# Layer of dilated window attention and gated linear recurrence with norms

A Trainium2 kernel in Tile, and a series of changes to it. Each change is traced through the code, then its result is given.

The kernel projects 4096 rows through eight weight groups, each fp32 operand being split into a rounded `hi` part and a remainder `lo` so that TensorE sums three products. The first phase fills the DRAM tiles `qk_d`, `v_d` and `sg_d` for three attention groups, and the fourth group follows in a second loop. From then on attention runs as a generator that `take` resumes by a cost budget: `score` contracts `Q1`, `Q2` and `K1`, `flip` transposes the weights, `weigh` applies the values, and `finish` merges dilations 16, 4 and 1. The recurrent heads run chunk by chunk in `hgrn_block`, each chunk in one PSUM bank `p`, with `att` holding the masked scores. Dependencies between tiles order the engines and DMAs, and `after` fixes the order of accumulation groups that share a bank.

## The inputs

The reference program's inputs, by name, type and shape:

~~~text
x: float32 [1, 4096, 1024]
positions: int32 [1, 4096]
w_in: float32 [1, 1024, 4096]
w_out: float32 [1, 1024, 1024]
mix_norm_w: float32 [1, 1024]
attn_out_norm_w: float32 [1, 512]
hgrn_out_norm_w: float32 [1, 512]
hgrn_lb_raw: float32 [2, 512]
final_norm_w: float32 [1024]
~~~

## The kernel

This version passes the check below.

~~~python
from contextlib import ExitStack
import numpy as np
import concourse.bacc as bacc
import concourse.bass as bass
import concourse.tile as tile
from concourse import mybir
from concourse._compat import with_exitstack
from concourse.bass_utils import run_bass_kernel_spmd
F32 = mybir.dt.float32
F32R = mybir.dt.float32r
I32 = mybir.dt.int32
U8 = mybir.dt.uint8
AF = mybir.ActivationFunctionType
ALU = mybir.AluOpType
AX = mybir.AxisListType
PSUM = bass.MemoryType.PSUM
DRAM = bass.MemoryType.DRAM
S = 4096
D = 1024
NB = 32
KT = 8
NH = 8
EPS = 1e-6
NEG = -1e30
TWO_PI = 6.283185307179586
C1 = 6.28125
C2 = float(np.float32(1.9353071795e-03))
C3 = TWO_PI - C1 - C2
MAGIC = 12582912.0
BIG = 1.0e19
ORDER = ["A0", "A1", "A2", "A3", "H0", "H1", "H2", "H3"]
def cols(t, r, d, j, n, p=slice(None)):
    a = r + d * 128 * j
    return t[p, a : a + d * (128 * n - 1) + 1 : d]
@with_exitstack
def layer(ctx: ExitStack, tc: tile.TileContext, x, xT, xP, pos, w_in, w_out, nw, anw, hnw, lbraw, fnw,
          ident_in, mask_in, trih_in, invf_in, out):
    nc = tc.nc
    V, A, G, T = nc.vector, nc.scalar, nc.gpsimd, nc.tensor
    dma = nc.sync.dma_start
    const = ctx.enter_context(tc.tile_pool(name="const", bufs=1))
    dram = ctx.enter_context(tc.tile_pool(name="scratch", bufs=1, space=DRAM))
    ps_p = ctx.enter_context(tc.tile_pool(name="ps_p", bufs=2, space=PSUM))
    ps_t = ctx.enter_context(tc.tile_pool(name="ps_t", bufs=3, space=PSUM))
    ps_o = ctx.enter_context(tc.tile_pool(name="ps_o", bufs=1, space=PSUM))
    ps_h = ctx.enter_context(tc.tile_pool(name="ps_h", bufs=1, space=PSUM))
    qk_d = [dram.tile([128, 4, S], F32, name=f"qk_d{p}") for p in range(4)]
    v_d = [dram.tile([S, 2, 128], F32, name=f"v_d{p}") for p in range(4)]
    sg_d = dram.tile([S, 512], F32, name="sg_d")
    y_d = dram.tile([S, D], F32, name="y_d")
    ml_d = dram.tile([NH, 2, 2, S], F32, name="ml_d")
    omlb_d = dram.tile([1, 512], F32, name="omlb_d")
    rstd_d = dram.tile([1, S], F32, name="rstd_d")
    ident = const.tile([128, 128], F32, name="ident")
    mask = const.tile([128, 256], F32, name="mask")
    trih = const.tile([128, 128], F32, name="trih")
    caus = const.tile([128, 128], U8, name="caus")
    nwt = const.tile([128, KT], F32, name="nwt")
    nnwt = const.tile([128, KT], F32, name="nnwt")
    mid = ExitStack()
    wp = mid.enter_context(tc.tile_pool(name="wp", bufs=8))
    xp = mid.enter_context(tc.tile_pool(name="xp", bufs=2))
    one = ExitStack()
    p1p = one.enter_context(tc.tile_pool(name="p1p", bufs=4))
    rcos = const.tile([128, NB, 8], F32, name="rcos")
    rsin = const.tile([128, NB, 8], F32, name="rsin")
    ssq = const.tile([128, NB], F32, name="ssq")
    rstd = const.tile([128, NB], F32, name="rstd")
    nrstd = const.tile([128, NB], F32, name="nrstd")
    dma(nwt, nw)
    V.tensor_scalar(nnwt, nwt, -1.0, None, op0=ALU.mult)
    def rotary_tables():
        su = p1p
        pt = su.tile([128, NB], I32, name="pt", bufs=1)
        pf = su.tile([128, NB], F32, name="pf", bufs=1)
        inv = su.tile([128, 8], F32, name="inv", bufs=1)
        dma(pt, pos)
        dma(inv, invf_in)
        V.tensor_copy(pf, pt)
        ang = su.tile([128, NB, 8], F32, name="ang", bufs=1)
        kk = su.tile([128, NB, 8], F32, name="kk", bufs=1)
        wrap = su.tile([128, NB, 8], F32, name="wrap", bufs=1)
        G.tensor_tensor(ang, pf.unsqueeze(2).to_broadcast([128, NB, 8]), inv.unsqueeze(1).to_broadcast([128, NB, 8]),
                        op=ALU.mult)
        G.tensor_scalar(kk, ang, 1.0 / TWO_PI, MAGIC, op0=ALU.mult, op1=ALU.add)
        G.tensor_scalar(kk, kk, MAGIC, None, op0=ALU.subtract)
        for c in (C1, C2, C3):
            V.scalar_tensor_tensor(ang, kk, -c, ang, op0=ALU.mult, op1=ALU.add)
        lim = 3.1415925
        G.tensor_scalar(kk, ang, TWO_PI / 4, None, op0=ALU.add)
        G.tensor_scalar(wrap, kk, TWO_PI / 2, -TWO_PI, op0=ALU.is_gt, op1=ALU.mult)
        G.tensor_tensor(kk, kk, wrap, op=ALU.add)
        for t in (ang, kk):
            G.tensor_scalar(t, t, lim, -lim, op0=ALU.min, op1=ALU.max)
        A.activation(rsin, ang, AF.Sin)
        A.activation(rcos, kk, AF.Sin)
    def constants():
        for t, src in ((ident, ident_in), (mask, mask_in), (trih, trih_in)):
            dma(t, src)
        V.tensor_scalar(caus, trih, 0.0, None, op0=ALU.is_gt)
    def lower_bounds():
        lb = p1p.tile([4, 2, 128], F32, name="lb", bufs=1)
        mx = p1p.tile([4, 128], F32, name="lbm", bufs=1)
        dma(lb, lbraw.rearrange("t (h e) -> h t e", h=4))
        V.tensor_max(mx, lb[:, 0], lb[:, 1])
        for t in range(2):
            V.tensor_sub(lb[:, t], lb[:, t], mx)
        A.activation(lb, lb, AF.Exp)
        V.tensor_add(mx, lb[:, 0], lb[:, 1])
        V.reciprocal(mx, mx)
        V.tensor_mul(mx, mx, lb[:, 1])
        dma(omlb_d.rearrange("o (h e) -> (o h) e", h=4), mx)
    def rsqrt(pool, u, n, scale, eps, tag):
        m = pool.tile([128, n], F32, name=tag + "m")
        V.tensor_scalar(m, u, scale, eps, op0=ALU.mult, op1=ALU.add)
        r = pool.tile([128, n], F32, name=tag + "r")
        A.activation(r, m, AF.Ln)
        A.activation(r, r, AF.Exp, scale=-0.5)
        q = pool.tile([128, n], F32, name=tag + "q")
        V.tensor_mul(q, r, r)
        V.tensor_mul(q, q, m)
        V.tensor_scalar(q, q, -0.5, 1.5, op0=ALU.mult, op1=ALU.add)
        V.tensor_mul(r, r, q)
        return r
    def after(i, j):
        tc.add_manual_dep(i.ins, j.ins.name, mybir.DependencyInfo(mybir.DependencyClass.NoSync, mybir.DependencyReason.DATA),
                          reason="order of accumulation groups in a bank")
    def fetch_w(g, k, rp, tag, bufs):
        raw = rp.tile([128, 512], F32, name=tag, bufs=bufs)
        dma(raw, w_in[g, k])
        return raw
    def load_w(g, wp, n, rp, tag, bufs, raws=()):
        for k in range(KT):
            raw = raws[k] if k < len(raws) else fetch_w(g, k, rp, tag, bufs)
            hi = wp.tile([128, 512], F32R, name="whi", bufs=n)
            lo = wp.tile([128, 512], F32R, name="wlo", bufs=n)
            if ORDER[g][0] == "H":
                parts = ((slice(0, 128), nnwt), (slice(128, 512), nwt))
            else:
                parts = ((slice(0, 512), nwt),)
            for c, s in parts:
                if ORDER[g][0] == "H":
                    V.tensor_scalar(hi[:, c], raw[:, c], s[:, k : k + 1], None, op0=ALU.mult)
                else:
                    A.activation(hi[:, c], raw[:, c], AF.Copy, scale=s[:, k : k + 1])
                V.scalar_tensor_tensor(lo[:, c], raw[:, c], s[:, k : k + 1], hi[:, c].bitcast(F32),
                                       op0=ALU.mult, op1=ALU.subtract)
            yield hi, lo
    def load_x(b, lo_eng):
        res = []
        with tc.high_priority():
            for h in range(2):
                raw = xp.tile([128, 512], F32, name="raw", bufs=3)
                dma(raw, xT[b, :, h * 512 : (h + 1) * 512])
                hi = xp.tile([128, 512], F32R, name="xhi", bufs=4)
                lo = xp.tile([128, 512], F32R, name="xlo", bufs=4)
                A.activation(hi, raw, AF.Copy)
                lo_eng.tensor_tensor(lo, raw, hi.bitcast(F32), op=ALU.subtract)
                res.append((hi, lo))
        return res
    def project(X, W):
        ps = ps_p.tile([128, 512], F32, name="proj")
        for k in range(KT):
            hi, lo = X[k // 4]
            c = slice((k % 4) * 128, (k % 4 + 1) * 128)
            whi, wlo = W[k]
            T.matmul(ps, hi[:, c], whi, start=(k == 0), stop=False)
            T.matmul(ps, hi[:, c], wlo, start=False, stop=False)
            T.matmul(ps, lo[:, c], whi, start=False, stop=(k == KT - 1))
        return ps
    def load_pair(t):
        res = []
        with tc.high_priority():
            for q in range(4):
                raw = xp.tile([128, 512], F32, name="raw", bufs=3)
                dma(raw, xP[t, :, q * 512 : (q + 1) * 512])
                hi = xp.tile([128, 512], F32R, name="xhi", bufs=4)
                lo = xp.tile([128, 512], F32R, name="xlo", bufs=4)
                A.activation(hi, raw, AF.Copy)
                G.tensor_tensor(lo, raw, hi.bitcast(F32), op=ALU.subtract)
                res.append((hi, lo))
        return res
    def accumulate(groups):
        first = None
        for k in range(KT):
            for g, (o, pairs) in enumerate(groups):
                for n, (l, r) in enumerate(pairs(k)):
                    m = T.matmul(o, l, r, start=first is None, stop=(k == KT - 1 and g == len(groups) - 1 and n == 2))
                    if first is None:
                        first = m
                    elif k == 0 and n == 0:
                        after(m, first)
    def project_T(X, W):
        ps = ps_p.tile([128, 512], F32, name="proj")
        def pairs(c):
            def f(k):
                xs = slice(k % 2 * 256, k % 2 * 256 + 256)
                (xh, xl), (wh, wl) = X[k // 2], W[k]
                return (wh[:, c], xh[:, xs]), (wh[:, c], xl[:, xs]), (wl[:, c], xh[:, xs])
            return f
        accumulate([(ps[:, 256 * n : 256 * (n + 1)], pairs(slice(128 * n, 128 * (n + 1)))) for n in range(2)])
        return ps
    def project_N(X, W):
        ps = ps_p.tile([128, 512], F32, name="proj")
        def pairs(n):
            def f(k):
                a = k % 2 * 256 + n * 128
                xs, c = slice(a, a + 128), slice(256, 512)
                (xh, xl), (wh, wl) = X[k // 2], W[k]
                return (xh[:, xs], wh[:, c]), (xh[:, xs], wl[:, c]), (xl[:, xs], wh[:, c])
            return f
        accumulate([(ps[:, 256 * n : 256 * (n + 1)], pairs(n)) for n in range(2)])
        return ps
    def row_sums(b):
        s2 = p1p.tile([128, 2], F32, name="s2")
        for h in range(2):
            xr = xp.tile([128, 512], F32, name="raw", bufs=3)
            dma(xr, x[b * 128 : (b + 1) * 128, h * 512 : (h + 1) * 512])
            A.activation(xr, xr, AF.Square, accum_out=s2[:, h : h + 1])
        V.tensor_add(ssq[:, b : b + 1], s2[:, 0:1], s2[:, 1:2])
    def row_stats(b):
        r = rsqrt(p1p, ssq[:, b : b + 1], 1, 1.0 / D, EPS, "rs")
        V.tensor_copy(rstd[:, b : b + 1], r)
        V.tensor_scalar(nrstd[:, b : b + 1], r, -1.0, None, op0=ALU.mult)
    def sigm(e):
        V.tensor_scalar(e, e, BIG, 1.0, op0=ALU.min, op1=ALU.add)
        A.activation(e, e, AF.Ln)
        A.activation(e, e, AF.Exp, scale=-1.0)
    def attn_rows(pool, p, b, ps, gv, pt_):
        bs = slice(b * 128, (b + 1) * 128)
        rt = pool.tile([128, 512], F32, name="rt")
        A.activation(rt, ps, AF.Copy, scale=rstd[:, b : b + 1])
        t2 = pool.tile([128, 4, 16], F32, name="rot")
        c = rt[:, 0:256].rearrange("p (q e) -> p q e", q=4)
        sn = rsin[:, b : b + 1, :].to_broadcast([128, 4, 8])
        V.scalar_tensor_tensor(t2[:, :, 0:8], c[:, :, 8:16], -1.0, sn, op0=ALU.mult, op1=ALU.mult)
        V.tensor_mul(t2[:, :, 8:16], c[:, :, 0:8], sn)
        c4 = c[:, :, 0:16].rearrange("p q (h e) -> p q h e", h=2)
        V.tensor_mul(c4, c4, rcos[:, b : b + 1, :].unsqueeze(1).to_broadcast([128, 4, 2, 8]))
        V.tensor_add(c[:, :, 0:16], c[:, :, 0:16], t2)
        hl = pool.tile([128, 2, 128], F32R, name="hl")
        rv = rt[:, 256:384].rearrange("p (q e) -> p q e", q=2)
        V.tensor_copy(hl[:, :, 0:64], rv)
        G.tensor_tensor(hl[:, :, 64:128], rv, hl[:, :, 0:64].bitcast(F32), op=ALU.subtract)
        dma(v_d[p][bs], hl.bitcast(F32))
        for q in range(2):
            T.transpose(pt_[:, q * 128 : (q + 1) * 128], rt[:, q * 128 : (q + 1) * 128], ident)
        st = pool.tile([128, 4, 128], F32R, name="stk")
        sf = st.rearrange("p n c -> p (n c)")
        A.activation(sf[:, 0:256], pt_, AF.Copy)
        V.tensor_sub(sf[:, 256:512], pt_, sf[:, 0:256].bitcast(F32))
        dma(qk_d[p][:, :, bs], st.bitcast(F32))
        e = pool.tile([128, 128], F32, name="sg")
        A.activation(e, rt[:, 384:512], AF.Exp, scale=-1.0)
        sigm(e)
        V.tensor_mul(e, e, rt[:, 384:512])
        V.tensor_mul(e, e, gv)
        dma(sg_d[bs, p * 128 : (p + 1) * 128], e)
    hst = {}
    def load_vec(pool, name):
        p = int(name[1])
        c = slice(p * 128, (p + 1) * 128)
        v0 = pool.tile([128, 128], F32, name="gv0" + name[0], bufs=3 if name[0] == "A" else 2)
        dma(v0, (anw if name[0] == "A" else hnw)[:, c].partition_broadcast(128))
        if name[0] == "A":
            return v0
        v1 = pool.tile([128, 2], F32, name="gv1", bufs=2)
        dma(v1[:, 0:1], omlb_d[:, c].rearrange("o c -> c o"))
        V.tensor_scalar(v1[:, 1:2], v1[:, 0:1], -1.0, None, op0=ALU.mult)
        return v0, v1
    def hgrn_gates(t, ps):
        omlb, nomlb = hvec[1][:, 0:1], hvec[1][:, 1:2]
        rb = hp.tile([128, 256], F32, name="hrb", bufs=2)
        dma(rb, rstd_d[:, t * 256 : (t + 1) * 256].partition_broadcast(128))
        z = hp.tile([128, 2, 256], F32, name="hz", bufs=1)
        e = hp.tile([128, 2, 256], F32, name="he", bufs=1)
        V.tensor_tensor(z, ps.rearrange("p (a c) -> p a c", a=2), rb.unsqueeze(1).to_broadcast([128, 2, 256]), op=ALU.mult)
        A.activation(e, z, AF.Exp, scale=-1.0)
        sigm(e)
        G.tensor_tensor(z[:, 1], z[:, 1], e[:, 1], op=ALU.mult)
        cum = hp.tile([128, 256], F32, name="hcum", bufs=1)
        A.activation(cum, e[:, 0], AF.Ln, scale=nomlb, bias=1.0)
        V.tensor_tensor_scan(cum, keep, cum, 0.0, op0=ALU.mult, op1=ALU.add)
        half = hp.tile([128, 2], F32, name="hhalf", bufs=1)
        V.tensor_scalar(half, cum[:, 127:256:128], 0.5, None, op0=ALU.mult)
        for n in range(2):
            c = slice(128 * n, 128 * (n + 1))
            V.tensor_scalar(cum[:, c], cum[:, c], half[:, n : n + 1], None, op0=ALU.subtract)
        ea = hp.tile([128, 256], F32, name="hea", bufs=2)
        A.activation(ea, cum, AF.Exp)
        A.activation(cum, cum, AF.Exp, scale=-1.0)
        qd = hp.tile([128, 256], F32, name="hqd", bufs=2)
        G.tensor_tensor(qd, z[:, 1], ea, op=ALU.mult)
        kd = hp.tile([128, 256], F32, name="hkd", bufs=2)
        V.scalar_tensor_tensor(kd, e[:, 0], omlb, cum, op0=ALU.mult, op1=ALU.mult)
        return qd, kd, ea
    def hgrn_values(t, ps):
        n0 = 2 * t % 4
        if n0 == 0:
            hst["gv"] = hp.tile([128, 4, 256], F32, name="hgv", bufs=2)
            hst["ss"] = hp.tile([128, 4], F32, name="hss", bufs=2)
        gv = hst["gv"][:, n0 : n0 + 2]
        for n in range(2):
            b = 2 * t + n
            A.activation(gv[:, n], ps[:, 256 * n : 256 * (n + 1)], AF.Copy, scale=rstd[:, b : b + 1])
        e = hp.tile([128, 2, 128], F32, name="heg", bufs=1)
        A.activation(e, gv[:, :, 0:128], AF.Exp, scale=-1.0)
        sigm(e)
        G.tensor_tensor(gv[:, :, 0:128], gv[:, :, 0:128], e, op=ALU.mult)
        G.tensor_tensor(gv[:, :, 0:128], gv[:, :, 0:128], hvec[0].unsqueeze(1).to_broadcast([128, 2, 128]), op=ALU.mult)
    def hgrn_block(hh, b, qd, kd, g):
        st = hst
        vo = st["gv"][:, b % 4, 128:256]
        p = ps_h.tile([128, 512], F32, name=f"hp{b % 2 + 1}")
        T.matmul(p[0:64, 0:128], kd[:, 0:64], qd, start=True, stop=True)
        T.matmul(p[64:128, 64:128], kd[:, 64:128], qd[:, 64:128], start=True, stop=True)
        T.transpose(p[:, 384:512], kd, ident)
        k = hp.tile([128, 128], F32, name="hk", bufs=2)
        A.activation(k, p[:, 384:512], AF.Copy)
        att = atts[b % 2]
        V.copy_predicated(att[0:64, :], caus[0:64, :], p[0:64, 0:128])
        V.copy_predicated(att[64:128, 64:128], caus[64:128, 64:128], p[64:128, 64:128])
        kv = T.matmul(p[:, 128:256], k, vo, start=True, stop=True)
        po = p[:, 256:384]
        o1 = T.matmul(po, att, vo, start=True, stop=(b == 0))
        after(o1, kv)
        if b > 0:
            sp = hp.tile([128, 128], F32, name="hs", bufs=2)
            V.tensor_scalar(sp, st["R"], st["g"], g, op0=ALU.mult, op1=ALU.mult)
            T.matmul(po, qd, sp, start=False, stop=True)
        R = hp.tile([128, 128], F32, name="hR", bufs=2)
        if b > 0:
            V.tensor_add(R, p[:, 128:256], sp)
        else:
            V.tensor_copy(R, p[:, 128:256])
        st["R"], st["g"] = R, g
        A.activation(vo, po, AF.Copy)
        sq = hp.tile([128, 128], F32, name="hsq", bufs=1)
        A.activation(sq, vo, AF.Square, accum_out=st["ss"][:, b % 4 : b % 4 + 1])
        if b % 4 == 3:
            r = rsqrt(hp, st["ss"], 4, 1.0 / 128, EPS, "hr")
            gv = st["gv"]
            for i in range(4):
                V.scalar_tensor_tensor(gv[:, i, 128:256], gv[:, i, 128:256], r[:, i : i + 1], gv[:, i, 0:128],
                                       op0=ALU.mult, op1=ALU.mult)
            b0 = b - 3
            dma(y_d[b0 * 128 : (b0 + 4) * 128, 512 + hh * 128 : 512 + (hh + 1) * 128].rearrange("(i p) c -> p i c", p=128),
                gv[:, :, 128:256])
    def load_q2(h, c0, n):
        cs = slice(c0, c0 + n)
        o = 64 * (h % 2)
        dma(Q2[o : o + 64, cs].bitcast(F32), qk_d[h // 2][o : o + 64, 2, cs])
    def load_qk(h, c0, n):
        cs = slice(c0, c0 + n)
        qk = qk_d[h // 2][64 * (h % 2) : 64 * (h % 2) + 64]
        o = 64 * (h % 2)
        dma(K1[o : o + 64, cs].bitcast(F32), qk[:, 1, cs])
        dma(K1[64 - o : 128 - o, cs].bitcast(F32), qk[:, 3, cs])
        dma(Q1[0:64, cs].bitcast(F32), qk[:, 0, cs])
        dma(Q1[64:128, cs].bitcast(F32), qk[:, 0, cs])
    def score(h, d, r, j0, ml, loc):
        e0 = 64 * (h % 2)
        es = slice(e0, e0 + 64)
        ps = ps_t.tile([128, 512], F32, name="att")
        pt = tp.tile([128, 512], F32, name="pt", bufs=5)
        off = 0
        parts = []
        for j in (j0, j0 + 1):
            nk = 2 if j else 1
            o = ps[:, off : off + 128 * nk]
            ks = (r, d, j - nk + 1, nk)
            T.matmul(o, cols(Q1, r, d, j, 1), cols(K1, *ks), start=True, stop=False)
            T.matmul(o, cols(Q2, r, d, j, 1, es), cols(K1, *ks, es), start=False, stop=True)
            parts.append((j, nk, o, off))
            off += 128 * nk
        for j, nk, o, off in parts:
            if d == 1:
                m, l = ml[:, 0, j, 2:3], ml[:, 1, j, 2:3]
            else:
                c = j * d + r
                m, l = ml[:, 0, c : c + 1], ml[:, 1, c : c + 1]
            p_ = pt[:, off : off + 128 * nk]
            V.tensor_tensor_reduce(out=p_, in0=o, in1=mask[:, 256 - 128 * nk : 256], scale=-0.125, scalar=3e38,
                                   op0=ALU.add, op1=ALU.min, accum_out=m)
            A.activation(p_, p_, AF.Exp, scale=-1.0, bias=m, accum_out=l)
            for k in range(nk):
                loc[(j - nk + 1 + k, j)] = pt[:, off + 128 * k : off + 128 * (k + 1)]
    def flip(d, j0, nb, loc):
        units = [(k, q) for k in (j0, j0 + 1) for q in (k, k + 1) if q < nb]
        w = 128 * len(units)
        ps = ps_t.tile([128, 512], F32, name="att")
        for n, u in enumerate(units):
            T.transpose(ps[:, n * 128 : (n + 1) * 128], loc[u], ident)
        ph = tp.tile([128, 512], F32R, name="ph", bufs=4)
        pl = tp.tile([128, 512], F32R, name="pl", bufs=4)
        A.activation(ph[:, :w], ps[:, :w], AF.Copy)
        V.tensor_sub(pl[:, :w], ps[:, :w], ph[:, :w].bitcast(F32))
        return {u: (ph, pl, n * 128) for n, u in enumerate(units)}
    def weigh(seq, out):
        po = ps_o.tile([128, 512], F32, name="po")
        steps = [(v, pp[:, o : o + 128 * n], c, n) for (v, (ph, pl, o), c, n) in seq for pp in (ph, pl)]
        for s, (v, rh, c, n) in enumerate(steps):
            T.matmul(po[:, 128 * c : 128 * (c + n)], v, rh, start=(s == 0), stop=(s == len(steps) - 1))
        return po
    def other(po, o, c=slice(0, 512)):
        t = tp.tile([128, 512], F32, name="pot", bufs=2)
        A.activation(t[o : o + 64, c], po[64 - o : 128 - o, c], AF.Copy)
        return t[o : o + 64, c]
    def exchange(h, di, ml, nat):
        d = (16, 4)[di]
        md = ml_d[h, di]
        for q in range(2):
            dma(md[q].rearrange("(b i r) -> i b r", i=128, r=d), ml[:, q, :].rearrange("i (b r) -> i b r", r=d))
        mr = tp.tile([32, 2, 128], F32, name="mr", bufs=1)
        dma(mr, md.rearrange("q (b i) -> b q i", i=128))
        return mr
    def arrive(di, mr, nat):
        ps = ps_t.tile([128, 2, 32], F32, name="att")
        for q in range(2):
            T.transpose(ps[:, q], mr[:, q], ident[0:32, 0:32])
        V.tensor_copy(nat[:, :, :, di], ps)
    def head(h):
        p, i = h // 2, h % 2
        nat = tp.tile([128, 2, NB, 3], F32, name="nat", bufs=2)
        pend = []
        for di, d in enumerate((16, 4, 1)):
            nb = NB // d
            sv = v_d[p].rearrange("(j p r) q c -> p r j q c", p=128, r=d)
            ml = nat if d == 1 else tp.tile([128, 2, NB], F32, name="ml", bufs=2)
            loc = {}
            ready = []
            for r in range(d):
                loc[r] = {}
                for j in range(0, nb, 2):
                    ready.append(("s", r, j))
            flips = [(r, j, min(j + 2, nb - 2)) for r in range(d) for j in range(0, nb, 2)]
            fl, carry, grp = {}, None, []
            vh = None
            for n in range(len(ready) + 2):
                if n < len(ready):
                    _, r, j = ready[n]
                    score(h, d, r, j, ml, loc[r])
                    yield 1.0
                done = n - 2
                while flips and flips[0][0] * (nb // 2) + flips[0][2] // 2 <= done:
                    r, j, _ = flips.pop(0)
                    first = (j % 4 == 0) if d != 16 else (r % 2 == 0)
                    if first:
                        vh = tp.tile([128, 4, 128], F32R, name="vh", bufs=3)
                        if d == 16:
                            for n2 in range(2):
                                dma(vh[:, 2 * n2 : 2 * n2 + 2].bitcast(F32), sv[:, r + n2, :, i, :])
                        else:
                            dma(vh.bitcast(F32), sv[:, r, j : j + 4, i, :])
                        fl = {}
                    f = flip(d, j, nb, loc[r])
                    fl.update({(r,) + u: x for u, x in f.items()})
                    yield 1.0
                    if first:
                        continue
                    if d == 16:
                        r0 = r - 1
                        seq = [(vh[:, 2 * n2], fl[(r0 + n2, 0, 0)], 2 * n2, 2) for n2 in range(2)]
                        seq += [(vh[:, 2 * n2 + 1], fl[(r0 + n2, 1, 1)], 2 * n2 + 1, 1) for n2 in range(2)]
                        po = weigh(seq, None)
                        pv = po.rearrange("p (r u) -> p r u", r=2)
                        V.tensor_tensor(OA[0:64].rearrange("p (u r) -> p r u", r=16)[:, r0 : r0 + 2, :],
                                        pv[0:64], other(po, 0).rearrange("p (r u) -> p r u", r=2), op=ALU.add)
                        yield 1.0
                        continue
                    j0 = j - 2
                    if j0 == 0:
                        carry = None
                    seq = [(vh[:, n2], fl[(r, j0 + n2, j0 + n2)], n2, 2) for n2 in (0, 2, 1)]
                    seq.append((vh[:, 3], fl[(r, j0 + 3, j0 + 3)], 3, 1))
                    if carry is not None:
                        seq.append(carry + (0, 1))
                    po = weigh(seq, None)
                    if j0 + 4 < nb:
                        carry = (vh[:, 3], fl[(r, j0 + 3, j0 + 4)])
                    if d == 4:
                        V.tensor_tensor(cols(OA, r, 4, j0, 4, slice(64, 128)), po[64:128], other(po, 64), op=ALU.add)
                        yield 1.0
                        continue
                    g = j0 // 4
                    if g % 2 == 0:
                        o1 = tp.tile([128, 512], F32, name="o1", bufs=2)
                    c1 = slice(256 * (g % 2), 256 * (g % 2 + 1))
                    for e, c in ((0, slice(0, 256)), (64, slice(256, 512))):
                        V.tensor_tensor(o1[e : e + 64, c1], po[e : e + 64, c], other(po, e, c), op=ALU.add)
                    if h + 1 < NH and g:
                        load_qk(h + 1, 512 * (g - 1), 512)
                        if g == 7:
                            load_qk(h + 1, 512 * g, 512)
                    yield 1.0
                    if g % 2:
                        yield from finish(h, 4 * (g - 1), o1, nat)
                if di and n == 3:
                    arrive(di - 1, pend.pop(), nat)
                if d == 4 and h + 1 < NH and n % 4 == 3:
                    load_q2(h + 1, 1024 * (n // 4), 1024)
            if d != 1:
                pend.append(exchange(h, di, ml, nat))
    def finish(h, b0, o1, nat):
        bs = slice(b0 * 128, (b0 + 8) * 128)
        sg = tp.tile([128, 8, 64], F32, name="sgt", bufs=1)
        dma(sg, sg_d[bs, 64 * h : 64 * h + 64].rearrange("(i p) c -> p i c", p=128))
        nm, ls = nat[:, 0, b0 : b0 + 8], nat[:, 1, b0 : b0 + 8]
        top = tp.tile([128, 8], F32, name="top", bufs=1)
        V.tensor_reduce(top, nm, axis=AX.X, op=ALU.min)
        wt = tp.tile([128, 8, 3], F32, name="wt", bufs=1)
        V.tensor_sub(wt, top.unsqueeze(2).to_broadcast([128, 8, 3]), nm)
        A.activation(wt, wt, AF.Exp)
        dw = tp.tile([128, 8, 3], F32, name="dw", bufs=1)
        V.tensor_mul(dw, wt, ls)
        den = tp.tile([128, 8], F32, name="den", bufs=1)
        V.reduce_sum(den, dw, axis=AX.X)
        V.tensor_mul(den, den, den)
        pr = tp.tile([128, 8, 3, 64], F32, name="pr", bufs=1)
        for u in range(4):
            ps = ps_t.tile([128, 2, 3, 64], F32, name="att")
            b = u // 2 * 4 + u % 2
            for n in range(2):
                c = slice((b0 + b + 2 * n) * 128, (b0 + b + 2 * n + 1) * 128)
                T.transpose(ps[:, n, 0:2].rearrange("p a b -> p (a b)"), OA[:, c], ident)
            T.transpose(ps[:, :, 2], o1[:, u * 128 : (u + 1) * 128], ident)
            bs2 = slice(b, b + 3, 2)
            V.tensor_tensor(pr[:, bs2], ps, wt[:, bs2].unsqueeze(3).to_broadcast([128, 2, 3, 64]), op=ALU.mult)
            yield 1.0
        num = tp.tile([128, 8, 64], F32, name="num", bufs=1)
        G.tensor_tensor(num, pr[:, :, 0], pr[:, :, 1], op=ALU.add)
        G.tensor_tensor(num, num, pr[:, :, 2], op=ALU.add)
        sq = pr[:, :, 0]
        A.activation(sq, num, AF.Square)
        ss = tp.tile([128, 8], F32, name="nss", bufs=1)
        V.reduce_sum(ss, sq, axis=AX.X)
        V.scalar_tensor_tensor(ss, den, 64 * EPS, ss, op0=ALU.mult, op1=ALU.add)
        r = rsqrt(tp, ss, 8, 1.0 / 64, 0.0, "nr")
        G.tensor_tensor(num, num, r.unsqueeze(2).to_broadcast([128, 8, 64]), op=ALU.mult)
        G.tensor_tensor(num, num, sg, op=ALU.mult)
        dma(y_d[bs, 64 * h : 64 * h + 64].rearrange("(i p) c -> p i c", p=128), num)
        yield 0.5
    HEAD_COST = 48 * 2 + 24 + 4 * 4.5
    def attention():
        load_q2(0, 0, S)
        for c0 in range(0, S, 1024):
            load_qk(0, c0, 1024)
        for h in range(NH):
            yield from head(h)
    def take(budget):
        while budget > 0 and queue:
            c = next(queue[0], None)
            if c is None:
                queue.pop(0)
            else:
                budget -= c
        return budget
    w1 = one.enter_context(tc.tile_pool(name="w1", bufs=8))
    W4 = [[], [], []]
    for n, t in enumerate(load_w(0, wp, 8, p1p, "wraw", 4)):
        W4[0].append(t)
        if n == 0:
            X = load_x(0, G)
            rotary_tables()
    ps0 = project(X, W4[0])
    row_sums(0)
    X1 = load_x(1, V)
    raws = [fetch_w(1, k, p1p, "wraw", 4) for k in range(4)]
    constants()
    gv = [load_vec(p1p, n) for n in ORDER[:3]]
    tc.strict_bb_all_engine_barrier()
    A.preload_act_table_set("natural_log_exp_and_others")
    def rows(g, b, ps):
        attn_rows(p1p, g, b, ps, gv[g], ps_t.tile([128, 256], F32, name="att"))
    with tc.high_priority():
        row_stats(0)
    rows(0, 0, ps0)
    for g in range(3):
        if g:
            W4[g] = list(load_w(g, w1, 16, p1p, "wraw", 4, raws if g == 1 else ()))
            rows(g, 0, project(X, W4[g]))
        ps0 = project(X1, W4[g])
        if g == 0:
            row_sums(1)
            row_stats(1)
        rows(g, 1, ps0)
    X = load_x(2, G)
    for b in range(2, NB):
        row_sums(b)
        row_stats(b)
        Xn = load_x(b + 1, G) if b + 1 < NB else None
        for g in range(3):
            rows(g, b, project(X, W4[g]))
        X = Xn
        if b == 5:
            lower_bounds()
    one.close()
    two = ExitStack()
    big = two.enter_context(tc.tile_pool(name="big", bufs=1))
    tp = two.enter_context(tc.tile_pool(name="tp", bufs=2))
    Q1 = big.tile([128, S], F32R, name="Q1")
    K1 = big.tile([128, S], F32R, name="K1")
    Q2 = big.tile([128, S], F32R, name="Q2")
    OA = big.tile([128, S], F32, name="OA")
    queue = [attention()]
    rate = NH * HEAD_COST / (5 * NB + 4.0)
    left = 0.0
    W = list(load_w(3, wp, 8, xp, "raw", 3))
    X = load_x(0, G)
    with tc.tile_pool(name="p1b", bufs=2) as p1b:
        pr_ = ps_h.tile([128, 512], F32, name="hp1")
        T.transpose(pr_[0:32, 0:128], rstd, ident)
        rr = p1b.tile([32, 128], F32, name="rr", bufs=1)
        V.tensor_copy(rr, pr_[0:32, 0:128])
        dma(rstd_d.rearrange("o (b p) -> (o b) p", p=128), rr)
        gv3 = load_vec(p1b, ORDER[3])
        for b in range(NB):
            Xn = load_x(b + 1, G) if b + 1 < NB else None
            attn_rows(p1b, 3, b, project(X, W), gv3, ps_h.tile([128, 256], F32, name="hp1"))
            X = Xn
            left = take(left + rate)
    three = ExitStack()
    hp = three.enter_context(tc.tile_pool(name="hp", bufs=1))
    atts = []
    for i in range(2):
        t = hp.tile([128, 128], F32, name=f"att{i}", bufs=1)
        V.memset(t, 0.0)
        atts.append(t)
    keep = hp.tile([128, 256], F32, name="keep", bufs=1)
    V.memset(keep, 1.0)
    V.memset(keep[:, 0:256:128], 0.0)
    W = list(load_w(4, wp, 8, xp, "raw", 3))
    X = load_pair(0)
    for g in range(4, 8):
        hvec = load_vec(hp, ORDER[g])
        for t in range(NB // 2):
            qd, kd, ea = hgrn_gates(t, project_T(X, W))
            hgrn_values(t, project_N(X, W))
            if (g, t) != (7, NB // 2 - 1):
                X = load_pair((t + 1) % (NB // 2))
            for n in range(2):
                c = slice(128 * n, 128 * (n + 1))
                hgrn_block(g - 4, 2 * t + n, qd[:, c], kd[:, c], ea[:, 128 * n + 127 : 128 * n + 128])
                left = take(left + rate)
        if g < 7:
            W = list(load_w(g + 1, wp, 8, xp, "raw", 3))
    def fetch_wo(n, k, rp, tag, bufs):
        raw = rp.tile([128, 512], F32, name=tag, bufs=bufs)
        dma(raw, w_out[k * 128 : (k + 1) * 128, n * 512 : (n + 1) * 512])
        return raw
    def split_wo(raw, hi, lo):
        A.activation(hi, raw, AF.Copy)
        V.tensor_sub(lo, raw, hi.bitcast(F32))
        return hi, lo
    def load_y(b):
        res = []
        for hf in range(2):
            yt = xp.tile([128, 512], F32, name="raw", bufs=3)
            dma(yt, y_d[b * 128 : (b + 1) * 128, hf * 512 : (hf + 1) * 512])
            pt_ = ps_h.tile([128, 512], F32, name=f"hp{hf + 1}")
            for k in range(4):
                c = slice(k * 128, (k + 1) * 128)
                T.transpose(pt_[:, c], yt[:, c], ident)
            hi = xp.tile([128, 512], F32R, name="xhi", bufs=4)
            lo = xp.tile([128, 512], F32R, name="xlo", bufs=4)
            A.activation(hi, pt_, AF.Copy)
            V.tensor_sub(lo, pt_, hi.bitcast(F32))
            res.append((hi, lo))
        return res
    WO = [[], []]
    for k in range(KT):
        raw = fetch_wo(0, k, xp, "raw", 3)
        WO[0].append(split_wo(raw, wp.tile([128, 512], F32R, name="whi", bufs=8), wp.tile([128, 512], F32R, name="wlo", bufs=8)))
    three.close()
    fp = two.enter_context(tc.tile_pool(name="fp", bufs=2))
    raws = [fetch_wo(1, k, fp, "woraw", 4) for k in range(4)]
    fnwt = fp.tile([128, D], F32, name="fnwt", bufs=1)
    dma(fnwt, fnw.partition_broadcast(128))
    take(10 ** 9)
    Y = [load_y(0), load_y(1)]
    ps0 = [project(Y[0], WO[0]), project(Y[1], WO[0])]
    w1hi = big.tile([128, S], F32R, name="w1hi", tag="Q1")
    w1lo = big.tile([128, S], F32R, name="w1lo", tag="K1")
    xr4 = big.tile([128, S], F32, name="xr4", tag="Q2")
    for k in range(KT):
        raw = raws[k] if k < 4 else fetch_wo(1, k, fp, "woraw", 4)
        c = slice(k * 512, (k + 1) * 512)
        WO[1].append(split_wo(raw, w1hi[:, c], w1lo[:, c]))
    xrs = {}
    def residual(b, n, ps):
        if b not in xrs:
            xrs[b] = xr4[:, b % 4 * D : (b % 4 + 1) * D]
            dma(xrs[b], x[b * 128 : (b + 1) * 128, :])
        cn = slice(n * 512, (n + 1) * 512)
        V.tensor_add(xrs[b][:, cn], ps, xrs[b][:, cn])
    def final_norm(b):
        xr = xrs.pop(b)
        ss = fp.tile([128, 2], F32, name="fss")
        for n in range(2):
            sq = fp.tile([128, 512], F32, name="fsq")
            A.activation(sq, xr[:, n * 512 : (n + 1) * 512], AF.Square, accum_out=ss[:, n : n + 1])
        V.tensor_add(ss[:, 0:1], ss[:, 0:1], ss[:, 1:2])
        r = rsqrt(fp, ss[:, 0:1], 1, 1.0 / D, EPS, "fr")
        V.scalar_tensor_tensor(xr, xr, r, fnwt, op0=ALU.mult, op1=ALU.mult)
        dma(out[b * 128 : (b + 1) * 128, :], xr)
    for b in range(2):
        residual(b, 0, ps0[b])
    for b in range(2):
        residual(b, 1, project(Y[b], WO[1]))
        final_norm(b)
    Yn = load_y(2)
    for b in range(2, NB):
        Yb, Yn = Yn, load_y(b + 1) if b + 1 < NB else None
        for n in range(2):
            residual(b, n, project(Yb, WO[n]))
        final_norm(b)
    two.close()
    mid.close()
def kernel(x, positions, w_in, w_out, mix_norm_w, attn_out_norm_w, hgrn_out_norm_w, hgrn_lb_raw, final_norm_w):
    f = np.float32
    xs = np.ascontiguousarray(x[0])
    xT = np.ascontiguousarray(xs.reshape(NB, 128, KT, 128).transpose(0, 3, 2, 1)).reshape(NB, 128, D)
    idx = []
    for name in ORDER:
        p = int(name[1])
        if name[0] == "A":
            for t in range(4):
                idx.append(np.arange(128) + 512 * t + 128 * p)
        else:
            for t in (1, 0, 3, 2):
                idx.append(np.arange(128) + 2048 + 512 * t + 128 * p)
    idx = np.concatenate(idx)
    w = np.ascontiguousarray(w_in[0][:, idx].reshape(KT, 128, 8, 512).transpose(2, 0, 1, 3))
    i = np.arange(128)
    t1 = np.where(i[:, None] <= i[None, :], 0.0, NEG).astype(f)
    t2 = np.where(i[:, None] >= i[None, :], 0.0, NEG).astype(f)
    arrays = {
        "x": xs,
        "xT": xT,
        "xP": np.ascontiguousarray(xs.reshape(NB // 2, 256, KT, 128).transpose(0, 3, 2, 1)).reshape(NB // 2, 128, 2 * D),
        "pos": np.ascontiguousarray(positions[0].reshape(NB, 128).T),
        "w_in": w,
        "w_out": np.ascontiguousarray(w_out[0]),
        "nw": np.ascontiguousarray(mix_norm_w[0].reshape(KT, 128).T),
        "anw": np.ascontiguousarray(attn_out_norm_w[0].reshape(1, 512)),
        "hnw": np.ascontiguousarray(hgrn_out_norm_w[0].reshape(1, 512)),
        "lbraw": np.ascontiguousarray(hgrn_lb_raw),
        "fnw": np.ascontiguousarray(final_norm_w.reshape(1, D)),
        "ident_in": np.eye(128, dtype=f),
        "mask_in": np.concatenate([t1, t2], axis=1),
        "trih_in": ((i[:, None] <= i[None, :]) - 0.5).astype(f),
        "invf_in": np.tile((f(500000.0) ** (-np.arange(8, dtype=f) * f(0.125))).astype(f), (128, 1)),
    }
    nc = bacc.Bacc("TRN2", target_bir_lowering=False, num_devices=1)
    args = [nc.dram_tensor(n, a.shape, mybir.dt.from_np(a.dtype), kind="ExternalInput").ap() for n, a in arrays.items()]
    o = nc.dram_tensor("out", (S, D), F32, kind="ExternalOutput").ap()
    with tile.TileContext(nc, schedule_with_timeline_sim=True) as tc:
        layer(tc, *args, o)
    r = run_bass_kernel_spmd(nc, [arrays], core_ids=[0])
    return r.results[0]["out"].reshape(1, S, D)
~~~

## The check

Each version is built for the chip and then run in the instruction-level simulator with its race detector on. The run must end, and the outputs must be finite and agree with the reference within bounds. A version can fail by a data race (a PSUM bank conflict among them), a semaphore race, a deadlock, NaN or inf, wrong values, a read of memory that it has not written, or a refusal by the build. The simulator fills memory that was never written with NaN and refuses most reads of bytes that still belong to an earlier tile. Tile gives a tile its slot at its first write; tiles of one tag take their slots in the order in which the code first writes them, while other ready work may be reordered; a deadlock over slots is found when the kernel is built.

## Change 1, to the kernel above

~~~diff
--- before.py
+++ after.py
@@ -542,9 +542,9 @@
         yield 0.5
     HEAD_COST = 48 * 2 + 24 + 4 * 4.5
     def attention():
-        load_q2(0, 0, S)
         for c0 in range(0, S, 1024):
             load_qk(0, c0, 1024)
+            yield 0.0
         for h in range(NH):
             yield from head(h)
     def take(budget):
~~~

The call `load_q2(0, 0, S)` is taken out of `attention`, and a `yield 0.0` is added after each `load_qk(0, c0, 1024)`. Two things are to be checked: whether every part of `Q2` that `score` reads for head 0 is written before that read, and whether `take` resumes `attention` correctly after a yield of `0.0`.

For `h = 0`, `score` sets `e0 = 0`, so its second matmul takes `cols(Q2, r, d, j, 1, es)` from partitions 0 to 63. `Q2` is written by `load_q2`, and the one call left is `load_q2(h + 1, 1024 * (n // 4), 1024)`, guarded by `d == 4`. Inside `head(0)` it receives head 1, so `o = 64` and it fills partitions 64 to 127. Partitions 0 to 63 are first written when `head(1)` loads for head 2.

`head(0)` starts with `d = 16`, and its first `score` reads `Q2[0:64, 0:2033:16]` before either load. `big` takes over space that `p1p` and `w1` gave up at `one.close()`, so these bytes still belong to tiles of the first phase, and the simulator refuses the read. A chip would multiply the leftovers into the scores.

In `take`, `c = 0.0` is not `None`. The generator stays in `queue`, the budget is unchanged, and the loop calls `next` again, so the four added yields do no harm.

Verdict: it reads memory that it has not written, or goes out of bounds.

Result: the version read memory that it had not written, or went out of bounds.

~~~text
RuntimeError: Attempt to read data for sbuf tensor Q2_6229 (id: 966) accessed memory that's potentially conflicting with
  - whi_366 (line 135, id: 88)
  - whi_552 (line 135, id: 140)
  - lb_1410 (line 102, id: 266)
  - lbm_1411 (line 103, id: 267)
  - sg_6038 (line 253, 
~~~

## Change 2, to the kernel above

~~~diff
--- before.py
+++ after.py
@@ -139,7 +139,7 @@
             else:
                 parts = ((slice(0, 512), nwt),)
             for c, s in parts:
-                if ORDER[g][0] == "H":
+                if False:
                     V.tensor_scalar(hi[:, c], raw[:, c], s[:, k : k + 1], None, op0=ALU.mult)
                 else:
                     A.activation(hi[:, c], raw[:, c], AF.Copy, scale=s[:, k : k + 1])
@@ -346,21 +346,13 @@
             b0 = b - 3
             dma(y_d[b0 * 128 : (b0 + 4) * 128, 512 + hh * 128 : 512 + (hh + 1) * 128].rearrange("(i p) c -> p i c", p=128),
                 gv[:, :, 128:256])
-    def load_q2(h, c0, n):
-        cs = slice(c0, c0 + n)
-        o = 64 * (h % 2)
-        dma(Q2[o : o + 64, cs].bitcast(F32), qk_d[h // 2][o : o + 64, 2, cs])
     def load_qk(h, c0, n):
         cs = slice(c0, c0 + n)
         qk = qk_d[h // 2][64 * (h % 2) : 64 * (h % 2) + 64]
-        o = 64 * (h % 2)
-        dma(K1[o : o + 64, cs].bitcast(F32), qk[:, 1, cs])
-        dma(K1[64 - o : 128 - o, cs].bitcast(F32), qk[:, 3, cs])
-        dma(Q1[0:64, cs].bitcast(F32), qk[:, 0, cs])
-        dma(Q1[64:128, cs].bitcast(F32), qk[:, 0, cs])
+        for t, u0, u1 in ((K1, 1, 3), (Q1, 0, 0), (Q2, 2, 2)):
+            dma(t[0:64, cs].bitcast(F32), qk[:, u0, cs])
+            dma(t[64:128, cs].bitcast(F32), qk[:, u1, cs])
     def score(h, d, r, j0, ml, loc):
-        e0 = 64 * (h % 2)
-        es = slice(e0, e0 + 64)
         ps = ps_t.tile([128, 512], F32, name="att")
         pt = tp.tile([128, 512], F32, name="pt", bufs=5)
         off = 0
@@ -370,7 +362,7 @@
             o = ps[:, off : off + 128 * nk]
             ks = (r, d, j - nk + 1, nk)
             T.matmul(o, cols(Q1, r, d, j, 1), cols(K1, *ks), start=True, stop=False)
-            T.matmul(o, cols(Q2, r, d, j, 1, es), cols(K1, *ks, es), start=False, stop=True)
+            T.matmul(o, cols(Q2, r, d, j, 1), cols(K1, *ks), start=False, stop=True)
             parts.append((j, nk, o, off))
             off += 128 * nk
         for j, nk, o, off in parts:
@@ -497,8 +489,6 @@
                         yield from finish(h, 4 * (g - 1), o1, nat)
                 if di and n == 3:
                     arrive(di - 1, pend.pop(), nat)
-                if d == 4 and h + 1 < NH and n % 4 == 3:
-                    load_q2(h + 1, 1024 * (n // 4), 1024)
             if d != 1:
                 pend.append(exchange(h, di, ml, nat))
     def finish(h, b0, o1, nat):
@@ -542,9 +532,9 @@
         yield 0.5
     HEAD_COST = 48 * 2 + 24 + 4 * 4.5
     def attention():
-        load_q2(0, 0, S)
         for c0 in range(0, S, 1024):
             load_qk(0, c0, 1024)
+            yield 0.0
         for h in range(NH):
             yield from head(h)
     def take(budget):
@@ -603,7 +593,8 @@
     Q2 = big.tile([128, S], F32R, name="Q2")
     OA = big.tile([128, S], F32, name="OA")
     queue = [attention()]
-    rate = NH * HEAD_COST / (5 * NB + 4.0)
+    HOLD = 7
+    rate = NH * HEAD_COST / (5 * NB + 4.0 + -4 - HOLD)
     left = 0.0
     W = list(load_w(3, wp, 8, xp, "raw", 3))
     X = load_x(0, G)
~~~

All weight `hi` parts move to `A.activation`, `load_qk` replaces `load_q2` and fills both halves of `Q2`, `score` contracts `Q2` over 128 partitions, and `rate` rises. Two things are to be checked: whether the halves of `Q2` and `K1` pair into the intended score terms, and whether `load_qk` rewrites `Q2` only after the current head's last `score` on those columns.

`sf[:, 0:256]` holds rounded q and k and `sf[:, 256:512]` the remainders, so entries 0 to 3 of `qk_d` are q hi, k hi, q lo, k lo. `load_qk` puts entry 1 in `K1[0:64]`, entry 3 in `K1[64:128]`, entry 0 in both halves of `Q1` and entry 2 in both halves of `Q2`. Over 128 partitions the first matmul gives q hi·k hi + q hi·k lo, and the second, with `start=False`, adds q lo·k hi + q lo·k lo. That is the full product.

The reload belongs to `d == 1`, a head's last pass. Group `g` is weighed at `n = 2g + 4` (17 for `g = 7`); later scores start at block `4g + 10` and read `K1` from block `4g + 9`, while `load_qk` ends at block `4g - 1`. For `g = 7`, `n = 17` lies past all 16 scores, so the final 512 columns are free too.

The rate 1104 / 153 spends 231 units in the fourth projection, under two heads of 138, touching `qk_d[0]` and `qk_d[1]` from the first phase. `lo` subtracts whatever `hi` holds.

Verdict: it passes the check.

Result: the version passed the check.

## Change 3, on top of change 2

~~~diff
--- before.py
+++ after.py
@@ -312,8 +312,7 @@
         st = hst
         vo = st["gv"][:, b % 4, 128:256]
         p = ps_h.tile([128, 512], F32, name=f"hp{b % 2 + 1}")
-        T.matmul(p[0:64, 0:128], kd[:, 0:64], qd, start=True, stop=True)
-        T.matmul(p[64:128, 64:128], kd[:, 64:128], qd[:, 64:128], start=True, stop=True)
+        T.matmul(p[:, 0:128], kd, qd, start=True, stop=True)
         T.transpose(p[:, 384:512], kd, ident)
         k = hp.tile([128, 128], F32, name="hk", bufs=2)
         A.activation(k, p[:, 384:512], AF.Copy)
@@ -609,7 +608,10 @@
             Xn = load_x(b + 1, G) if b + 1 < NB else None
             attn_rows(p1b, 3, b, project(X, W), gv3, ps_h.tile([128, 256], F32, name="hp1"))
             X = Xn
-            left = take(left + rate)
+            if b < 4:
+                next(queue[0])
+            if b >= HOLD:
+                left = take(left + rate)
     three = ExitStack()
     hp = three.enter_context(tc.tile_pool(name="hp", bufs=1))
     atts = []
~~~

One full matmul of `kd` and `qd` replaces the two partial ones in `hgrn_block`, and the fourth projection loop steps `queue[0]` four times, then calls `take` from `HOLD` on. Two things are to be checked: whether the wider `start=True` write leaves the other results in `p` intact, and whether the four `next` calls issue head 0's loads from a complete `qk_d[0]`.

In `p` the scores take columns 0:128, `kv` 128:256, `po` 256:384 and the transpose 384:512. The Trainium skill's page "PSUM — Partial Sum Buffer" states that a group's first matmul clears written-bits over its bank, not data, so finished results survive. Only `po` accumulates, by `T.matmul(po, qd, sp, start=False, stop=True)` after `o1`. `o1` reads `att`, which the masked copies fill from the scores; `after(o1, kv)` puts it behind `kv`, and `kv` reads the transposed `k`. All three clearing writes therefore precede `o1`, and its bits last. The newly written `p[64:128, 0:64]`, where every key follows its query and the exponent can overflow, is named by neither masked copy, so what it holds reaches no result.

`attention` suspends after each `load_qk`, so the calls at `b` = 0 to 3 load columns from 0, 1024, 2048 and 3072. The 32 writes of `qk_d[0]` come from `rows(0, b, ...)`, traced before `queue` exists, and the loads depend on them; this loop writes `qk_d[3]`. At `b = 7` `take` resumes into `head(0)`. The 25 + 128 = 153 calls match the divisor of `rate`, and `take(10 ** 9)` drains any remainder.

Verdict: it passes the check.

Result: the version passed the check.

## Change 4, on top of change 3

~~~diff
--- before.py
+++ after.py
@@ -312,13 +312,13 @@
         st = hst
         vo = st["gv"][:, b % 4, 128:256]
         p = ps_h.tile([128, 512], F32, name=f"hp{b % 2 + 1}")
-        T.matmul(p[:, 0:128], kd, qd, start=True, stop=True)
+        T.matmul(p[0:64, 0:128], kd[:, 0:64], qd, start=True, stop=True)
+        T.matmul(p[64:128, 64:128], kd[:, 64:128], qd[:, 64:128], start=True, stop=True)
         T.transpose(p[:, 384:512], kd, ident)
         k = hp.tile([128, 128], F32, name="hk", bufs=2)
         A.activation(k, p[:, 384:512], AF.Copy)
         att = atts[b % 2]
-        V.copy_predicated(att[0:64, :], caus[0:64, :], p[0:64, 0:128])
-        V.copy_predicated(att[64:128, 64:128], caus[64:128, 64:128], p[64:128, 64:128])
+        V.copy_predicated(att, caus, p[:, 0:128])
         kv = T.matmul(p[:, 128:256], k, vo, start=True, stop=True)
         po = p[:, 256:384]
         o1 = T.matmul(po, att, vo, start=True, stop=(b == 0))
~~~

The full score matmul in `hgrn_block` is split into two partial ones, and the two `copy_predicated` calls become one over all of `att`, `caus` and `p[:, 0:128]`. Two things are to be checked: whether the entries of `att` where `caus` is zero stay at zero, and whether every element of `p[:, 0:128]` is written before `copy_predicated` reads it.

`V.memset(t, 0.0)` clears both `att` buffers. `caus` is 1 where `trih` is positive, that is where the key index does not exceed the query index. In rows 64 to 127, columns 0 to 63, every key lies after its query, so the predicate is 0 there and the copy leaves `att` at zero, as at every other masked entry.

The matmuls write `p[0:64, 0:128]` and `p[64:128, 64:128]`, 8192 + 4096 = 12288 elements. `V.copy_predicated(att, caus, p[:, 0:128])` reads 16384. The other writers of `p` use columns 128:256, 256:384 and 384:512, so the 4096 elements of `p[64:128, 0:64]` are never written in this tile.

For `b = 0` the tag is `hp1`, with one buffer in `ps_h`. Its earlier tiles include the `[128, 256]` one of the fourth projection loop, whose two transposes filled columns 0:256 on all 128 partitions. Those bytes still belong to that tile, and the first `hgrn_block` has its read refused. On a chip the zero predicate would discard the stale values; only the simulator's rule is broken.

Verdict: it reads memory that it has not written, or goes out of bounds.

Result: the version read memory that it had not written, or went out of bounds.

~~~text
RuntimeError: Attempt to read data for psum tensor hp1_10599 (id: 441) accessed memory that's potentially conflicting with
  - hp1_10234 (line 609, id: 431)
~~~
